# A change to a kernel

A Trainium2 kernel in Tile for eight cores. Each change is traced through the code before it is run; then its result is given, and at the end why.

## The reference

~~~python
import jax, jax.numpy as jnp
from jax import lax
import numpy as np
D_MODEL = 1024
BATCH = 1
SEQ = 1024
DEPTH = 1
MIX_WIDTH = D_MODEL
CONV_WIDTH = MIX_WIDTH // 2
CONV_GROUPS = 8
CONV_K = 3
RET_WIDTH = MIX_WIDTH - CONV_WIDTH
RET_HEADS = 4
RET_HEAD_DIM = RET_WIDTH // RET_HEADS
RET_CHUNK = 128
ROPE_BASE = 10000.0
D_FF = 4 * D_MODEL
NORM_EPS = 1e-6
IN_COLS = 3 * CONV_WIDTH + 4 * RET_WIDTH
kernel_name = "hymba_conv_retention_hybrid"
def rms_norm(x, g, eps=NORM_EPS):
    xf = x.astype(jnp.float32)
    y = xf * lax.rsqrt(jnp.mean(xf * xf, axis=-1, keepdims=True) + eps)
    return (y * g.astype(jnp.float32)).astype(x.dtype)
def group_rms_norm(x, g, n_groups, eps=NORM_EPS):
    shp = x.shape
    xg = x.reshape(shp[:-1] + (n_groups, shp[-1] // n_groups)).astype(jnp.float32)
    y = xg * lax.rsqrt(jnp.mean(xg * xg, axis=-1, keepdims=True) + eps)
    return (y.reshape(shp) * g.astype(jnp.float32)).astype(x.dtype)
def rotary(x, positions):
    half = x.shape[-1] // 2
    inv_freq = 1.0 / (ROPE_BASE ** (jnp.arange(half, dtype=jnp.float32) / half))
    ang = positions.astype(jnp.float32)[:, None] * inv_freq[None, :]
    cos = jnp.cos(ang)[None, :, None, :].astype(x.dtype)
    sin = jnp.sin(ang)[None, :, None, :].astype(x.dtype)
    x1, x2 = x[..., :half], x[..., half:]
    return jnp.concatenate([x1 * cos - x2 * sin, x2 * cos + x1 * sin], axis=-1)
def causal_dwconv3(u, w):
    up = jnp.pad(u, ((0, 0), (CONV_K - 1, 0), (0, 0)))
    s = u.shape[1]
    return up[:, 0:s] * w[0] + up[:, 1:s + 1] * w[1] + up[:, 2:s + 2] * w[2]
def chunkwise_retention(q, k, v):
    b, s, h, d = q.shape
    nc = s // RET_CHUNK
    dt = q.dtype
    to_chunks = lambda t: t.reshape(b, nc, RET_CHUNK, h, d).transpose(0, 3, 1, 2, 4)
    qc, kc, vc = to_chunks(q), to_chunks(k), to_chunks(v)
    log_gamma = jnp.log(1.0 - 2.0 ** (-5.0 - jnp.arange(h, dtype=jnp.float32)))
    idx = jnp.arange(RET_CHUNK, dtype=jnp.float32)
    diff = idx[:, None] - idx[None, :]
    intra_decay = jnp.where(diff[None] >= 0,
                            jnp.exp(log_gamma[:, None, None] * jnp.maximum(diff, 0.0)[None]),
                            0.0).astype(dt)
    zeta = jnp.exp(log_gamma[:, None] * (RET_CHUNK - 1 - idx)[None]).astype(dt)
    xi = jnp.exp(log_gamma[:, None] * (idx + 1.0)[None]).astype(dt)
    chunk_decay = jnp.exp(log_gamma * RET_CHUNK).astype(dt)
    scores = jnp.einsum('bhncd,bhnmd->bhncm', qc, kc) * intra_decay[None, :, None]
    o_intra = jnp.einsum('bhncm,bhnme->bhnce', scores, vc)
    kv = jnp.einsum('bhnmd,bhnme->nbhde', kc * zeta[None, :, None, :, None], vc)
    def step(state, kv_n):
        new_state = chunk_decay[None, :, None, None] * state + kv_n
        return new_state, state
    _, s_prev = lax.scan(step, jnp.zeros_like(kv[0]), kv)
    o_cross = jnp.einsum('bhncd,nbhde->bhnce', qc * xi[None, :, None, :, None], s_prev)
    o = o_intra + o_cross
    return o.transpose(0, 2, 3, 1, 4).reshape(b, s, h, d)
def hybrid_mixer(u, w_in, conv_w, conv_norm_g, ret_norm_g, w_out):
    b, s, _ = u.shape
    z = u @ w_in
    c0 = 3 * CONV_WIDTH
    cb, cc, ch = jnp.split(z[..., :c0], 3, axis=-1)
    rq, rk, rv, rg = jnp.split(z[..., c0:], 4, axis=-1)
    y_conv = cb * causal_dwconv3(cc * ch, conv_w)
    y_conv = group_rms_norm(y_conv, conv_norm_g, CONV_GROUPS)
    positions = jnp.arange(s)
    q = rotary(rq.reshape(b, s, RET_HEADS, RET_HEAD_DIM), positions)
    k = rotary(rk.reshape(b, s, RET_HEADS, RET_HEAD_DIM), positions) * (RET_HEAD_DIM ** -0.5)
    v = rv.reshape(b, s, RET_HEADS, RET_HEAD_DIM)
    o = chunkwise_retention(q, k, v).reshape(b, s, RET_WIDTH)
    y_ret = group_rms_norm(o, ret_norm_g, RET_HEADS) * jax.nn.silu(rg)
    return jnp.concatenate([y_conv, y_ret], axis=-1) @ w_out
def sq_relu_mlp(u, w_up, w_down):
    hdn = jax.nn.relu(u @ w_up)
    return (hdn * hdn) @ w_down
def setup_float32(seed: int = 0) -> dict:
    key = jax.random.key(0)
    ks = jax.random.split(key, 11)
    f32 = jnp.float32
    x = jax.random.normal(ks[0], (BATCH, SEQ, D_MODEL), f32)
    norm1_g = 1.0 + 0.05 * jax.random.normal(ks[1], (D_MODEL,), f32)
    w_in = jax.random.normal(ks[2], (D_MODEL, IN_COLS), f32) * D_MODEL ** -0.5
    conv_w = jax.random.normal(ks[3], (CONV_K, CONV_WIDTH), f32) * CONV_K ** -0.5
    conv_norm_g = 1.0 + 0.05 * jax.random.normal(ks[4], (CONV_WIDTH,), f32)
    ret_norm_g = 1.0 + 0.05 * jax.random.normal(ks[5], (RET_WIDTH,), f32)
    w_out = jax.random.normal(ks[6], (MIX_WIDTH, D_MODEL), f32) * MIX_WIDTH ** -0.5
    norm2_g = 1.0 + 0.05 * jax.random.normal(ks[7], (D_MODEL,), f32)
    w_up = jax.random.normal(ks[8], (D_MODEL, D_FF), f32) * D_MODEL ** -0.5
    w_down = jax.random.normal(ks[9], (D_FF, D_MODEL), f32) * D_FF ** -0.5
    final_norm_g = 1.0 + 0.05 * jax.random.normal(ks[10], (D_MODEL,), f32)
    return {"x": x, "norm1_g": norm1_g, "w_in": w_in, "conv_w": conv_w,
            "conv_norm_g": conv_norm_g, "ret_norm_g": ret_norm_g, "w_out": w_out,
            "norm2_g": norm2_g, "w_up": w_up, "w_down": w_down,
            "final_norm_g": final_norm_g}
def reference_float32(x, norm1_g, w_in, conv_w, conv_norm_g, ret_norm_g, w_out,
              norm2_g, w_up, w_down, final_norm_g):
    h = x
    for _ in range(DEPTH):
        h = h + hybrid_mixer(rms_norm(h, norm1_g), w_in, conv_w, conv_norm_g, ret_norm_g, w_out)
        h = h + sq_relu_mlp(rms_norm(h, norm2_g), w_up, w_down)
    return rms_norm(h, final_norm_g)
_drawn_inputs = setup_float32
def setup_float32(seed=0):
    import zlib
    import numpy as np
    out = dict(_drawn_inputs(seed))
    spreads = {}
    factors = {'ret_norm_g': 3.195, 'conv_norm_g': 2.812}
    for name, (base, spread) in spreads.items():
        noise = np.random.default_rng([zlib.crc32(name.encode()), seed]).standard_normal(out[name].shape)
        drawn = base * np.exp(spread * noise) if base else spread * noise
        out[name] = __import__('jax').numpy.asarray(drawn.astype(out[name].dtype))
    for name, factor in factors.items():
        out[name] = (out[name] * factor).astype(out[name].dtype)
    return out
def setup_inputs():
    return {k: jnp.asarray(v).astype(jnp.bfloat16) for k, v in setup_float32(0).items()}
def reference(**inputs):
    out = reference_float32(**{k: v.astype(jnp.float32) for k, v in inputs.items()})
    return jax.tree.map(lambda v: v.astype(jnp.bfloat16), out)
~~~

## The kernel

This version passes the check below. Lines that stand in the diff are not repeated here, as marked.

~~~python
import numpy as np
import ml_dtypes
from concourse import mybir, bass
from concourse.libnrt import PhysicalAddress, get_dma_mask_from_physical, logical_to_physical_core_id
from concourse.kernels.custom_comms.operand import DstId, remote_transfer
BF = mybir.dt.bfloat16
F32 = mybir.dt.float32
AF = mybir.ActivationFunctionType
ALU = mybir.AluOpType
ET = mybir.EngineType
# ... lines 11 to 16 stand in the diff
    }
def _tables():
    bf = lambda a: np.ascontiguousarray(a.astype(np.float32)).astype(ml_dtypes.bfloat16)
    ident = np.eye(128)
    swap = np.zeros((128, 128))
    for j in range(128):
        swap[(j + 64) % 128, j] = 1.0
    ones = np.full((128, 128), 1.0 / 128)
    blk = np.kron(np.eye(2), np.full((64, 64), 1.0 / 64))
    cst = bf(np.concatenate([ident, swap, ones, blk], axis=1))
    inv = 1.0 / (10000.0 ** (np.arange(64) / 64.0))
    cs = np.zeros((2, 128, 1024))
    for half in range(2):
        ang = inv[:, None] * (np.arange(512) + 512 * half)[None, :]
        cs[half, :, :512] = np.concatenate([np.cos(ang)] * 2, axis=0)
        cs[half, :, 512:] = np.concatenate([-np.sin(ang), np.sin(ang)], axis=0)
    dec = np.zeros((4, 128, 1024))
    zeta = np.zeros((4, 128, 4), np.float32)
    r = np.arange(512)
    for h in range(4):
        lg = np.log(1.0 - 2.0 ** (-5.0 - h))
        f = r[None, :] - np.arange(128)[:, None]
        dec[h, :, :512] = np.where(f >= 0, np.exp(lg * np.maximum(f, 0)), 0.0) * 128 ** -0.5
        dec[h, :, 512:] = np.exp(lg * (r + 1.0))[None, :]
        zeta[h] = (np.exp(lg * (511.0 - r)) * 128 ** -0.5).reshape(4, 128).T
    return cst, bf(cs.reshape(256, 1024)), bf(dec.reshape(512, 1024)), zeta.reshape(512, 4)
def _phys(lg, arm):
    return logical_to_physical_core_id(lg, arm.node_id_4, trn_type="TRN2")
def _engines(arm, targets):
    base = arm.logical % 128 - arm.logical % 8
    me = arm.pa.phys
    phs = [_phys(base + t, arm) for t in targets]
    legal = [get_dma_mask_from_physical(me, p) for p in phs]
    per = 16 // len(targets)
    order = sorted(range(len(targets)), key=lambda i: bin(legal[i]).count("1"))
    taken, masks = 0, [0] * len(targets)
    narrow = 0
    for l in legal:
        if bin(l).count("1") < 16:
            narrow |= l
    for i in order:
        free = legal[i] & ~taken
        pick = [e for e in range(16) if free >> e & 1 and not narrow >> e & 1]
        pick += [e for e in range(16) if free >> e & 1 and narrow >> e & 1]
        if bin(legal[i]).count("1") < 16:
            pick = [e for e in range(16) if free >> e & 1]
        pick = pick[:per]
        masks[i] = sum(1 << e for e in pick)
        taken |= masks[i]
    return [(PhysicalAddress.from_phys(p), m) for p, m in zip(phs, masks)]
def _xfer(pa, mask, sem, src, dst):
    return remote_transfer(dst_ids=[DstId(rid=pa.rid, pnc=pa.pnc)], dma_engine_mask=mask,
                           remote_sem=sem.sem, src=src, dst=dst)
def kernel(tc, ins, outs):
    nc = tc.nc
    out = outs[0][0]
    x = ins["x"][0]
    cst_np, cs_np, dec_np, zeta_np = _tables()
    cst_d = nc.inline_tensor(cst_np, name="cst_d")
    cs_d = nc.inline_tensor(cs_np, name="cs_d")
# ... lines 77 to 86 stand in the diff
        sin = sb.tile([128, 128], BF, name="sin")
# ... lines 88 to 207 stand in the diff
                PE.matmul(sw[:], lhsT=swap, rhs=zb[:], start=True, stop=True)
                a = sb.tile([128, 512], BF, name="ra" + nm, tag="ra")
                b = sb.tile([128, 512], BF, name="rb" + nm, tag="rb")
                r = sb.tile([128, 512], BF, name="rr" + nm)
                DVE.tensor_tensor(a[:], zb[:], cs[:, 0:512], ALU.mult)
# ... lines 213 to 219 stand in the diff
                    PE.matmul(zv[:, 128 * t:128 * t + 128], lhsT=xT[:, k, 128 * t:128 * t + 128], rhs=wz["v"][:, k, :],
                              start=(k == 0), stop=(k == 7))
            v = sb.tile([128, 4, 128], BF, name="v")
            ACT.copy(v[:].rearrange("p t e -> p (t e)"), zv[:])
            kt = bank("kt", BF, 1024)
            for t in range(4):
                PE.transpose(kt[:, 128 * t:128 * t + 128], kr[:, 128 * t:128 * t + 128], ident)
# ... lines 227 to 239 stand in the diff
            for i in range(4):
                n = 512 - 128 * i
                sc = bank(f"sc{i}")
                PE.matmul(sc[:, 0:n], lhsT=kr[:, 128 * i:128 * i + 128], rhs=qr[:, 128 * i:512], start=True, stop=True)
# ... lines 244 to 376 stand in the diff
~~~

## The check

Each version is built for the chip and then run in the instruction-level simulator with its race detector on. The run must end, and the outputs must be finite and agree with the reference within bounds. A version can fail by a data race, a semaphore race, a deadlock, NaN or inf, wrong values, a read of memory that it has not written, or a refusal by the build. The simulator fills memory that was never written with NaN and refuses most reads of bytes that still belong to an earlier tile. Tile gives a tile its slot at its first write; tiles of one tag take their slots in the order in which the code first writes them, while other ready work may be reordered; a deadlock over slots is found when the kernel is built. The race detector takes semaphore waits and drains, with what follows from them, as order. Queue order serves between TensorE's matmuls and transposes, except in the row-tile case below; on another engine it does not order a compute instruction's write after an earlier compute instruction's read, whatever the distance. It also counts as data races, when nothing orders them, two engines on one PSUM bank and 32-partition quadrant, reads included; two matmuls from different row tiles of one tiling mode into one bank and quadrant; and two Pool instructions in which different Q7 cores both read or both write the same 16 partitions, the cores being counted from each operand's start partition. A wait on an engine's compute instruction covers its earlier compute instructions. Most reads of SBUF or PSUM bytes last written under another tensor's name are refused, padding included.

## Change 1, to the kernel above

~~~diff
--- before.py
+++ after.py
@@ -11,6 +11,7 @@
 EPS = 1e-6
 def input_shard_spec():
     return {
+        "x": (None, "hbm", None),
         "w_up": (None, "hbm"),
         "w_down": (None, "hbm"),
         "final_norm_g": ("hbm",),
@@ -77,10 +78,22 @@
     dec_d = nc.inline_tensor(dec_np, name="dec_d")
     zeta_d = nc.inline_tensor(zeta_np, name="zeta_d")
     PE, ACT, DVE, POOL, SP = nc.tensor, nc.scalar, nc.vector, nc.gpsimd, nc.sync
+    SYNC = mybir.DependencyInfo(mybir.DependencyClass.Sync, mybir.DependencyReason.DATA)
     with tc.sbuf_pool(name="sb", bufs=1) as sb, tc.psum_pool(name="ps", bufs=8) as ps:
         def bank(name, dt=F32, w=512):
             return ps.tile([128, w], dt, name=name, tag="b")
+        flow = []
+        def bulk(out_, in_, depth=3, after=()):
+            d = SP.dma_start(out=out_, in_=in_)
+            if len(flow) >= depth:
+                tc.add_manual_dep(d.ins, flow[-depth].ins.name, SYNC, reason="pace")
+            for a in after:
+                tc.add_manual_dep(d.ins, a.ins.name, SYNC, reason="pace")
+            flow.append(d)
+            return d
         nc.scalar.preload_act_table_set("natural_log_exp_and_others")
+        g1r = sb.tile([1, 1024], BF, name="g1r")
+        ACT.dma_start(out=g1r[:], in_=ins["norm1_g"][:].rearrange("(a c) -> a c", a=1))
         cst = sb.tile([128, 512], BF, name="cst")
         ACT.dma_start(out=cst[:], in_=cst_d[:])
         ident, swap, ones, blk = (cst[:, 128 * i:128 * i + 128] for i in range(4))
@@ -88,120 +101,141 @@
         halo = sb.tile([128, 2], BF, name="halo")
         YR = sb.tile([128, 8, 128], BF, name="YR")
         YC = sb.tile([128, 8, 128], BF, name="YC")
-        hP = [sb.tile([128, 2, 4, 128], BF, name=f"hP{g}") for g in range(4)]
-        sqP = [sb.tile([128, 1], F32, name=f"sqP{s}") for s in range(2)]
-        gat = [sb.tile([128, 8, 512], BF, name=f"gat{s}") for s in range(2)]
-        POOL.memset(sin[:], 0.0)
-        POOL.memset(halo[:], 0.0)
+        xr = [sb.tile([128, 512], BF, name=f"xr{s}") for s in range(2)]
+        u2P = sb.tile([128, 4, 256], BF, name="u2P")
+        ss2P = sb.tile([128, 2], F32, name="ss2P")
+        hP = [sb.tile([128, 4, 256], BF, name=f"hP{g}") for g in range(4)]
+        PIECES = ((0, 0, 512), (1, 0, 256), (1, 256, 256))
+        gat = [sb.tile([128, 8, w + 2], BF, name=f"gat{i}") for i, (_, _, w) in enumerate(PIECES)]
+        DVE.memset(sin[:], 0.0)
+        DVE.memset(halo[:], 0.0)
         eps = sb.tile([128, 1], F32, name="eps")
-        POOL.memset(eps[:], EPS)
+        DVE.memset(eps[:], EPS)
+        one1 = sb.tile([1, 128], BF, name="one1")
+        DVE.memset(one1[:], 1.0)
+        warm = sb.tile([128, 512], BF, name="warm")
+        DVE.memset(warm[:], 0.0)
+        xq = [sb.tile([128, 2, 1024], BF, name=f"xq{i}", tag="big4", bufs=4) for i in range(2)]
+        xt = [xq[t // 2][:, t % 2, :] for t in range(4)]
+        for t in range(2):
+            SP.dma_start(out=xt[t], in_=x[128 * t:128 * t + 128, :])
         pid = SP.partition_id()
         half = SP.snap(pid % 2, min_val=0, max_val=1)
         head = SP.snap(pid // 2, min_val=0, max_val=3)
         hc = SP.snap(head * 128, min_val=0, max_val=384)
-        xtt = [sb.tile([128, 2, 1024], BF, name=f"xt{t}", tag="big4", bufs=4) for t in range(2)]
-        xt = [xtt[t // 2][:, t % 2, :] for t in range(4)]
-        for t in range(4):
-            SP.dma_start(out=xt[t], in_=x[bass.ds(half * 512 + t * 128, 128), :])
-        vec = sb.tile([21, 128], BF, name="vec")
-        ACT.dma_start(out=vec[0:8, :], in_=ins["norm1_g"][:].rearrange("(k p) -> k p", p=128))
-        g2v = ins["norm2_g"][:].rearrange("(k p) -> k p", p=128)
-        SP.dma_start(out=vec[8:12, :], in_=g2v[bass.ds(half * 4, 4), :])
-        SP.dma_start(out=vec[12:16, :], in_=g2v[bass.ds(4 - half * 4, 4), :])
-        SP.dma_start(out=vec[16:19, :], in_=ins["conv_w"][:, bass.ds(hc, 128)])
-        SP.dma_start(out=vec[19:20, :], in_=ins["conv_norm_g"][:].rearrange("(a c) -> a c", a=1)[:, bass.ds(hc, 128)])
-        SP.dma_start(out=vec[20:21, :], in_=ins["ret_norm_g"][:].rearrange("(a c) -> a c", a=1)[:, bass.ds(hc, 128)])
         win = ins["w_in"][:].rearrange("(k p) c -> p k c", p=128)
-        wz, big = {}, []
+        wz = {}
+        wpair = {}
+        def load_w(nm, j):
+            if nm in "kq":
+                wpair["v" if nm == "k" else "g"] = w2 = sb.tile([128, 2, 8, 128], BF, name="wz_" + nm, tag="big4", bufs=4)
+                wz[nm] = w2[:, 0]
+            elif nm in wpair:
+                wz[nm] = wpair[nm][:, 1]
+            else:
+                wz[nm] = sb.tile([128, 8, 128], BF, name="wz_" + nm)[:]
+            bulk(wz[nm], win[:, :, bass.ds(hc + j * 512, 128)])
+        load_w("k", 4)
+        for t in range(2, 4):
+            bulk(xt[t], x[128 * t:128 * t + 128, :])
+        vec = sb.tile([9, 128], BF, name="vec")
         cs = sb.tile([128, 1024], BF, name="cs")
         dec = sb.tile([128, 1024], BF, name="dec")
         zeta = sb.tile([128, 4], F32, name="zeta")
-        def load_w(nm, j):
-            if nm in "kq":
-                big.append(sb.tile([128, 2, 8, 128], BF, name="wz2" + nm, tag="big4", bufs=4))
-            if nm in "kvqg":
-                wz[nm] = big[-1][:, "kvqg".index(nm) % 2]
-            else:
-                wz[nm] = sb.tile([128, 8, 128], BF, name="wz_" + nm)[:]
-            SP.dma_start(out=wz[nm], in_=win[:, :, bass.ds(hc + j * 512, 128)])
-        load_w("k", 4)
-        SP.dma_start(out=cs[:], in_=cs_d[bass.ds(half * 128, 128), :])
+        load_w("v", 5)
+        bulk(cs[:], cs_d[bass.ds(half * 128, 128), :])
         SP.dma_start(out=zeta[:], in_=zeta_d[bass.ds(hc, 128), :])
-        load_w("v", 5)
         load_w("q", 3)
-        SP.dma_start(out=dec[:], in_=dec_d[bass.ds(hc, 128), :])
+        SP.dma_start(out=vec[0:4, :], in_=ins["norm2_g"][:].rearrange("(k p) -> k p", p=128)[bass.ds(half * 4, 4), :])
+        SP.dma_start(out=vec[4:7, :], in_=ins["conv_w"][:, bass.ds(hc, 128)])
+        SP.dma_start(out=vec[7:8, :], in_=ins["conv_norm_g"][:].rearrange("(a c) -> a c", a=1)[:, bass.ds(hc, 128)])
+        SP.dma_start(out=vec[8:9, :], in_=ins["ret_norm_g"][:].rearrange("(a c) -> a c", a=1)[:, bass.ds(hc, 128)])
         load_w("g", 6)
+        bulk(dec[:], dec_d[bass.ds(hc, 128), :])
         load_w("cc", 1)
         load_w("ch", 2)
         load_w("cb", 0)
-        wo = sb.tile([128, 8, 1024], BF, name="wo")
+        wo = sb.tile([128, 8, 512], BF, name="wo")
         wov = ins["w_out"][:].rearrange("(k p) c -> p k c", p=128)
-        for kk in (4, 6, 0, 2):
-            SP.dma_start(out=wo[:, kk:kk + 2, 0:512], in_=wov[:, kk:kk + 2, bass.ds(half * 512, 512)])
-            SP.dma_start(out=wo[:, kk:kk + 2, 512:1024], in_=wov[:, kk:kk + 2, bass.ds(512 - half * 512, 512)])
-        xr = [sb.tile([128, 1024], BF, name=f"xr{s}") for s in range(2)]
-        for s in range(2):
-            rows = bass.ds(hc + s * 512, 128)
-            SP.dma_start(out=xr[s][:, 0:512], in_=x[rows, bass.ds(half * 512, 512)])
-            SP.dma_start(out=xr[s][:, 512:1024], in_=x[rows, bass.ds(512 - half * 512, 512)])
-        xT = sb.tile([128, 8, 512], BF, name="xT", tag="big8")
+        for kk in (4, 0):
+            bulk(wo[:, kk:kk + 4, :], wov[:, kk:kk + 4, bass.ds(half * 512, 512)])
         gf = sb.tile([128, 512], BF, name="gf")
-        SP.dma_start(out=gf[:], in_=ins["final_norm_g"][:].rearrange("(a c) -> a c", a=1).broadcast_to([128, 512]))
         with tc.collective(
-            replica_groups=[list(range(8))], sems=12,
-            shared_outs=[sin[:], halo[:], YR[:], YC[:], *[t[:] for t in hP], *[t[:] for t in sqP], *[t[:] for t in gat]],
+            replica_groups=[list(range(8))], sems=14,
+            shared_outs=[t[:] for t in (sin, halo, YR, YC, *xr, u2P, ss2P, *hP, *gat)],
         ) as cc:
-            s_state, s_halo, s_yr, s_yc = cc.sems[0:4]
-            s_h, s_sq, s_gat = cc.sems[4:8], cc.sems[8:10], cc.sems[10:12]
-            def pair_send(pairs, sem, only_first=False):
+            s_state, s_halo, s_yr, s_yc, s_x, s_u, s_ss = cc.sems[0:7]
+            s_h, s_gat = cc.sems[7:11], cc.sems[11:14]
+            def pair_send(src, dst, sem, first_only=False):
                 for arm in tc.SwitchCoreId([ET.Pool], n=256):
                     me = arm.logical % 8
-                    if only_first and me % 2:
-                        cc.wait_inc(sem, 16, acquire=[d for _, d in pairs])
+                    if first_only and me % 2:
+                        cc.wait_inc(sem, 16, acquire=[dst])
                         continue
                     (pa, mask), = _engines(arm, [me ^ 1])
-                    cc.remote_dma_fused([_xfer(pa, mask, sem, pairs[0][0], pairs[0][1])])
-                if not only_first:
-                    cc.wait_inc(sem, 16, acquire=[d for _, d in pairs])
+                    cc.remote_dma_fused([_xfer(pa, mask, sem, src, dst)])
+                if not first_only:
+                    cc.wait_inc(sem, 16, acquire=[dst])
             def spread(src, dst, sem):
                 for arm in tc.SwitchCoreId([ET.Pool], n=256):
                     me = arm.logical % 8
-                    routes = _engines(arm, list(range(8)))
                     cc.remote_dma_fused([
                         _xfer(pa, mask, sem, src[:, 128 * (t // 2):128 * (t // 2) + 128], dst[:, me, :])
-                        for t, (pa, mask) in enumerate(routes)])
+                        for t, (pa, mask) in enumerate(_engines(arm, list(range(8))))])
                 cc.wait_inc(sem, 16, acquire=[dst[:]])
-            vps = bank("vps", BF, 1024)
-            PE.transpose(vps[:, 0:21], vec[:], cst[0:21, 0:21])
-            vt = sb.tile([128, 21], F32, name="vt")
-            DVE.tensor_copy(vt[:], vps[:, 0:21])
-            vtb = sb.tile([128, 16], BF, name="vtb")
-            DVE.tensor_copy(vtb[:], vps[:, 0:16])
-            def rms_rstd(dst, ss, n):
-                t = sb.tile([128, 1], F32, name="lnt", tag="lnt", bufs=4)
+            for arm in tc.SwitchCoreId([ET.Pool], n=256):
+                me = arm.logical % 8
+                targets = [me, me ^ 1]
+                cc.remote_dma_fused([
+                    _xfer(pa, mask, s_x, xt[me // 2][:, 512 * (t % 2):512 * (t % 2) + 512], xr[me % 2][:])
+                    for t, (pa, mask) in zip(targets, _engines(arm, targets))])
+            cc.wait_inc(s_x, 16, acquire=[xr[0][:], xr[1][:]])
+            wp = bank("wp")
+            for i in range(8):
+                PE.matmul(wp[:], lhsT=warm[:, 0:128], rhs=warm[:], start=True, stop=True)
+            g1b = sb.tile([128, 1024], BF, name="g1b")
+            for n in range(2):
+                gp = bank("gp")
+                PE.matmul(gp[:], lhsT=one1[:], rhs=g1r[:, 512 * n:512 * n + 512], start=True, stop=True)
+                DVE.tensor_copy(g1b[:, 512 * n:512 * n + 512], gp[:])
+            def rms_rstd(dst, ss, n, power=-0.5):
+                t = sb.tile(list(ss.shape), F32, name="lnt", tag="lnt", bufs=4)
                 ACT.activation(t[:], ss, AF.Ln, bias=eps[:], scale=1.0 / n)
-                ACT.activation(dst, t[:], AF.Exp, scale=-0.5)
+                ACT.activation(dst, t[:], AF.Exp, scale=power)
+            xT = sb.tile([128, 8, 512], BF, name="xT", tag="big8", bufs=1)
             for t in range(4):
-                junk = sb.tile([128, 1024], BF, name="junk", tag="junk", bufs=2)
+                junk = sb.tile([128, 1024], BF, name="junk", tag="t2", bufs=6)
                 ss = sb.tile([128, 1], F32, name="ss", tag="ss", bufs=4)
                 rs = sb.tile([128, 1], F32, name="rs", tag="rs", bufs=4)
                 ACT.activation(junk[:], xt[t], AF.Square, accum_out=ss[:])
+                xg = sb.tile([128, 1024], BF, name="xg", tag="t2", bufs=6)
+                POOL.tensor_tensor(xg[:], xt[t], g1b[:], ALU.mult)
                 rms_rstd(rs[:], ss[:], 1024)
-                xn = sb.tile([128, 1024], BF, name="xn", tag="xn", bufs=2)
-                DVE.tensor_scalar(xn[:], xt[t], rs[:], None, ALU.mult)
+                xn = sb.tile([128, 1024], BF, name="xn", tag="t2", bufs=6)
+                DVE.tensor_scalar(xn[:], xg[:], rs[:], None, ALU.mult)
                 tp = bank("tp", BF, 1024)
                 for k in range(8):
                     PE.transpose(tp[:, 128 * k:128 * k + 128], xn[:, 128 * k:128 * k + 128], ident)
-                DVE.tensor_tensor(
-                    xT[:, :, 128 * t:128 * t + 128], tp[:].rearrange("p (k r) -> p k r", k=8),
-                    vtb[:, 0:8].rearrange("p (k a) -> p k a", a=1).broadcast_to([128, 8, 128]), ALU.mult)
-            def z_tile(nm):
+                tv = tp[:].rearrange("p (k r) -> p k r", k=8)
+                if t < 2:
+                    DVE.tensor_copy(xT[:, :, 128 * t:128 * t + 128], tv)
+                else:
+                    DVE.tensor_copy(xT[:, 0:4, 128 * t:128 * t + 128], tv[:, 0:4, :])
+                    ACT.copy(xT[:, 4:8, 128 * t:128 * t + 128], tv[:, 4:8, :])
+            vps = bank("vps", BF, 1024)
+            PE.transpose(vps[:, 0:9], vec[:], cst[0:9, 0:9])
+            vt = sb.tile([128, 9], F32, name="vt")
+            ACT.copy(vt[:], vps[:, 0:9])
+            def z_tile(nm, parts=1):
                 z = bank("z" + nm)
-                for k in range(8):
-                    PE.matmul(z[:], lhsT=wz[nm][:, k, :], rhs=xT[:, k, :], start=(k == 0), stop=(k == 7))
+                w = 512 // parts
+                for i in range(parts):
+                    for k in range(8):
+                        PE.matmul(z[:, w * i:w * i + w], lhsT=wz[nm][:, k, :], rhs=xT[:, k, w * i:w * i + w],
+                                  start=(k == 0), stop=(k == 7))
                 return z
-            def rope(nm):
-                z = z_tile(nm)
+            def rope(nm, parts=1):
+                z = z_tile(nm, parts)
                 zb = sb.tile([128, 512], BF, name="zb" + nm, tag="zb")
                 ACT.copy(zb[:], z[:])
                 sw = bank("sw" + nm)
@@ -213,7 +247,7 @@
                 DVE.tensor_tensor(b[:], sw[:], cs[:, 512:1024], ALU.mult)
                 DVE.tensor_tensor(r[:], a[:], b[:], ALU.add)
                 return r
-            kr = rope("k")
+            kr = rope("k", 2)
             zv = bank("zv")
             for t in range(4):
                 for k in range(8):
@@ -227,13 +261,25 @@
             kz = sb.tile([128, 4, 128], BF, name="kz")
             DVE.tensor_tensor(kz[:], kt[:, 0:512].rearrange("p (t d) -> p t d", t=4),
                               zeta[:].rearrange("p (t a) -> p t a", a=1).broadcast_to([128, 4, 128]), ALU.mult)
+            zq_r = rope("q")
             st = bank("st")
             for t in range(4):
                 PE.matmul(st[:, 0:128], lhsT=kz[:, t, :], rhs=v[:, t, :], start=(t == 0), stop=(t == 3))
             sout = sb.tile([128, 128], BF, name="sout")
             ACT.copy(sout[:], st[:, 0:128])
-            pair_send([(sout[:], sin[:])], s_state, only_first=True)
-            qr = rope("q")
+            pair_send(sout[:], sin[:], s_state, first_only=True)
+            zg = z_tile("g")
+            f32t = lambda nm: sb.tile([128, 512], F32, name=nm, tag="f", bufs=4)
+            ga, ge, gl, gd = f32t("ga"), f32t("ge"), f32t("gl"), f32t("gd")
+            ACT.activation(ga[:], zg[:], AF.Abs)
+            ACT.activation(ge[:], ga[:], AF.Exp, scale=-1.0)
+            ACT.activation(gl[:], ge[:], AF.Ln, bias=1.0)
+            DVE.scalar_tensor_tensor(gd[:], zg[:], 0.0, gl[:], ALU.min, ALU.subtract)
+            gs = sb.tile([128, 512], BF, name="gs")
+            ACT.activation(gs[:], gd[:], AF.Exp)
+            sg = sb.tile([128, 512], BF, name="sg")
+            DVE.tensor_tensor(sg[:], zg[:], gs[:], ALU.mult)
+            qr = zq_r
             qx = sb.tile([128, 512], BF, name="qx")
             DVE.tensor_tensor(qx[:], qr[:], dec[:, 512:1024], ALU.mult)
             sm = []
@@ -244,133 +290,158 @@
                 m = sb.tile([128, n], BF, name=f"sm{i}")
                 DVE.tensor_tensor(m[:], sc[:, 0:n], dec[:, 0:n], ALU.mult)
                 sm.append(m)
-            zg = z_tile("g")
-            eg = sb.tile([128, 512], F32, name="eg", tag="f", bufs=3)
-            ACT.activation(eg[:], zg[:], AF.Exp, scale=-1.0)
-            eg1 = sb.tile([128, 512], F32, name="eg1", tag="f", bufs=3)
-            DVE.tensor_scalar(eg1[:], eg[:], 1.0, None, ALU.add)
-            sg0 = sb.tile([128, 512], F32, name="sg0", tag="f", bufs=3)
-            DVE.reciprocal(sg0[:], eg1[:])
-            sg = sb.tile([128, 512], BF, name="sg")
-            DVE.tensor_tensor(sg[:], zg[:], sg0[:], ALU.mult)
             o = bank("o")
             for i in range(4):
                 PE.matmul(o[:, 128 * i:512], lhsT=v[:, i, :], rhs=sm[i][:], start=(i == 0), stop=False)
             PE.matmul(o[:], lhsT=sin[:], rhs=qx[:], start=False, stop=True)
-            def group_rstd(src, mat, nm):
-                sq = sb.tile([128, 512], BF, name="sq" + nm)
-                ACT.activation(sq[:], src, AF.Square)
+            def group_rstd(dst, src, mat, nm, c0, w):
+                sq = sb.tile([128, w], BF, name="sq" + nm, tag="sqg", bufs=2)
+                ACT.activation(sq[:], src[:, c0:c0 + w], AF.Square)
                 ms = bank("ms" + nm)
-                PE.matmul(ms[:], lhsT=mat, rhs=sq[:], start=True, stop=True)
-                l = sb.tile([128, 512], F32, name="l" + nm, tag="f", bufs=3)
-                ACT.activation(l[:], ms[:], AF.Ln, bias=eps[:])
-                r = sb.tile([128, 512], BF, name="r" + nm)
-                ACT.activation(r[:], l[:], AF.Exp, scale=-0.5)
-                return r
-            rr = group_rstd(o[:], ones, "r")
+                PE.matmul(ms[:, 0:w], lhsT=mat, rhs=sq[:], start=True, stop=True)
+                l = sb.tile([128, w], F32, name="l" + nm, tag="lg", bufs=2)
+                ACT.activation(l[:], ms[:, 0:w], AF.Ln, bias=eps[:])
+                ACT.activation(dst[:, c0:c0 + w], l[:], AF.Exp, scale=-0.5)
+            rr = sb.tile([128, 512], BF, name="rr")
+            group_rstd(rr, o, ones, "r", 0, 512)
             yr0 = sb.tile([128, 512], BF, name="yr0")
-            DVE.scalar_tensor_tensor(yr0[:], o[:], vt[:, 20:21], rr[:], ALU.mult, ALU.mult)
+            DVE.scalar_tensor_tensor(yr0[:], o[:], vt[:, 8:9], rr[:], ALU.mult, ALU.mult)
             yr = sb.tile([128, 512], BF, name="yr")
-            DVE.tensor_tensor(yr[:], yr0[:], sg[:], ALU.mult)
-            spread(yr, YR, s_yr)
+            yr_i = DVE.tensor_tensor(yr[:], yr0[:], sg[:], ALU.mult)
             zcc = z_tile("cc")
-            ccb = sb.tile([128, 512], F32, name="ccb", tag="f", bufs=3)
+            ccb = f32t("ccb")
             ACT.copy(ccb[:], zcc[:])
             zch = z_tile("ch")
             u = sb.tile([128, 514], BF, name="u")
             DVE.tensor_tensor(u[:, 2:514], zch[:], ccb[:], ALU.mult)
             uh = sb.tile([128, 2], BF, name="uh")
             DVE.tensor_copy(uh[:], u[:, 512:514])
-            pair_send([(uh[:], halo[:])], s_halo, only_first=True)
+            pair_send(uh[:], halo[:], s_halo, first_only=True)
+            spread(yr, YR, s_yr)
             DVE.tensor_copy(u[:, 0:2], halo[:])
             c1 = sb.tile([128, 512], BF, name="c1")
             c2 = sb.tile([128, 512], BF, name="c2")
-            c3 = sb.tile([128, 512], BF, name="c3", tag="c1")
-            DVE.tensor_scalar(c1[:], u[:, 2:514], vt[:, 18:19], None, ALU.mult)
-            DVE.scalar_tensor_tensor(c2[:], u[:, 1:513], vt[:, 17:18], c1[:], ALU.mult, ALU.add)
-            DVE.scalar_tensor_tensor(c3[:], u[:, 0:512], vt[:, 16:17], c2[:], ALU.mult, ALU.add)
-            zcb = z_tile("cb")
+            c3 = sb.tile([128, 512], BF, name="c3")
+            DVE.tensor_scalar(c1[:], u[:, 2:514], vt[:, 6:7], None, ALU.mult)
+            DVE.scalar_tensor_tensor(c2[:], u[:, 1:513], vt[:, 5:6], c1[:], ALU.mult, ALU.add)
+            DVE.scalar_tensor_tensor(c3[:], u[:, 0:512], vt[:, 4:5], c2[:], ALU.mult, ALU.add)
             yc0 = sb.tile([128, 512], BF, name="yc0")
-            DVE.tensor_tensor(yc0[:], zcb[:], c3[:], ALU.mult)
-            rc = group_rstd(yc0[:], blk, "c")
+            rc = sb.tile([128, 512], BF, name="rc")
             yc = sb.tile([128, 512], BF, name="yc")
-            DVE.scalar_tensor_tensor(yc[:], yc0[:], vt[:, 19:20], rc[:], ALU.mult, ALU.mult)
+            zcb = [bank("zcb0"), bank("zcb1")]
+            for i in range(2):
+                for k in range(8):
+                    PE.matmul(zcb[i][:, 0:256], lhsT=wz["cb"][:, k, :], rhs=xT[:, k, 256 * i:256 * i + 256], start=(k == 0), stop=(k == 7))
+            for i in range(2):
+                c = slice(256 * i, 256 * i + 256)
+                DVE.tensor_tensor(yc0[:, c], zcb[i][:, 0:256], c3[:, c], ALU.mult)
+                group_rstd(rc, yc0, blk, f"c{i}", 256 * i, 256)
+                yc_i = DVE.scalar_tensor_tensor(yc[:, c], yc0[:, c], vt[:, 7:8], rc[:, c], ALU.mult, ALU.mult)
             spread(yc, YC, s_yc)
-            wu = [sb.tile([128, 8, 512], BF, name=f"wu{g}", tag="big8" if g == 3 else f"wu{g}") for g in range(4)]
+            wu = [sb.tile([128, 8, 512], BF, name=f"wu{g}", tag="big8" if g == 3 else f"wu{g}", bufs=1) for g in range(4)]
             wuv = ins["w_up"][:].rearrange("(k p) c -> p k c", p=128)
             for g in range(4):
-                SP.dma_start(out=wu[g][:, 0:4, :], in_=wuv[:, bass.ds(half * 4, 4), 512 * g:512 * g + 512])
-                SP.dma_start(out=wu[g][:, 4:8, :], in_=wuv[:, bass.ds(4 - half * 4, 4), 512 * g:512 * g + 512])
+                bulk(wu[g][:, 0:4, :], wuv[:, bass.ds(half * 4, 4), 512 * g:512 * g + 512])
+                bulk(wu[g][:, 4:8, :], wuv[:, bass.ds(4 - half * 4, 4), 512 * g:512 * g + 512])
             wdv = ins["w_down"][:].rearrange("(f p) c -> p f c", p=128)
             wd = [sb.tile([128, 4, 512], BF, name=f"wd{i}", tag="big4" if i >= 4 else f"wd{i}", bufs=4 if i >= 4 else 1) for i in range(8)]
-            for i in range(4):
-                SP.dma_start(out=wd[i][:], in_=wdv[:, bass.ds(half * 16 + 4 * i, 4), :])
-            for i in range(4):
-                SP.dma_start(out=wd[4 + i][:], in_=wdv[:, bass.ds(16 - half * 16 + 4 * i, 4), :])
-            hres = [sb.tile([128, 1024], F32, name=f"hres{s}") for s in range(2)]
-            u2T = sb.tile([128, 2, 8, 128], BF, name="u2T")
-            po = [[bank(f"po{s}{n}") for n in range(2)] for s in range(2)]
-            for src, k0, first in ((YR, 4, True), (YC, 0, False)):
+            for i in range(8):
+                off = half * 16 + 4 * i if i < 4 else 16 - half * 16 + 4 * (i - 4)
+                bulk(wd[i][:], wdv[:, bass.ds(off, 4), :])
+            SP.dma_start(out=gf[:], in_=ins["final_norm_g"][:].rearrange("(a c) -> a c", a=1).broadcast_to([128, 512]))
+            po = [bank(f"po{i}") for i in range(4)]
+            pc = lambda c: po[c][:, 0:256]
+            for c in range(4):
+                for h in range(4):
+                    PE.matmul(pc(c), lhsT=wo[:, 4 + h, 128 * c:128 * c + 128], rhs=YR[:, 2 * h:2 * h + 2, :], start=(h == 0), stop=False)
                 for s in range(2):
-                    for n in range(2):
-                        for h in range(4):
-                            PE.matmul(po[s][n][:], lhsT=src[:, 2 * h + s, :], rhs=wo[:, k0 + h, 512 * n:512 * n + 512],
-                                      start=(first and h == 0), stop=(not first and h == 3))
+                    PE.matmul(pc(c)[:, 128 * s:128 * s + 128], lhsT=xr[s][:, 128 * c:128 * c + 128], rhs=ident, start=False, stop=False)
+            hb = sb.tile([128, 4, 256], BF, name="hb")
+            u2 = sb.tile([128, 4, 256], BF, name="u2")
+            for c in range(4):
+                for h in range(4):
+                    PE.matmul(pc(c), lhsT=wo[:, h, 128 * c:128 * c + 128], rhs=YC[:, 2 * h:2 * h + 2, :], start=False, stop=(h == 3))
+                DVE.tensor_scalar(u2[:, c, :], pc(c), vt[:, c:c + 1], None, ALU.mult)
+                ACT.copy(hb[:, c, :], pc(c))
+            pair_send(u2[:], u2P[:], s_u)
+            hO = [sb.tile([128, 4, 256], BF, name=f"hO{g}", tag="t2", bufs=6) for g in range(4)]
+            pu = {}
+            def up(b, ks):
+                if b not in pu:
+                    pu[b] = bank("pu")
+                for j in range(2):
+                    f = 256 * (b % 2) + 128 * j
+                    for k in ks:
+                        PE.matmul(pu[b][:, 256 * j:256 * j + 256], lhsT=wu[b // 2][:, k, f:f + 128],
+                                  rhs=(u2 if k < 4 else u2P)[:, k % 4, :], start=(k == 0 and j == 0), stop=(k == 7 and j == 1))
+            def relu2(b):
+                rl = sb.tile([128, 512], BF, name="rl", tag="rl", bufs=3)
+                ACT.activation(rl[:], pu[b][:], AF.Relu)
+                j = 2 * (b % 2)
+                DVE.tensor_tensor(hO[b // 2][:, j:j + 2, :].rearrange("p j r -> p (j r)"), rl[:], rl[:], ALU.mult)
+                if b % 2:
+                    pair_send(hO[b // 2][:], hP[b // 2][:], s_h[b // 2])
+            for b in range(4):
+                up(b, range(4))
+            hT = bank("hT", BF, 1024)
             for s in range(2):
-                for n in range(2):
-                    DVE.tensor_tensor(hres[s][:, 512 * n:512 * n + 512], po[s][n][:], xr[s][:, 512 * n:512 * n + 512], ALU.add)
-                junk2 = sb.tile([128, 1024], BF, name="junk2", tag="junk", bufs=2)
-                ss2 = sb.tile([128, 1], F32, name="ss2", tag="ss", bufs=4)
-                rs2 = sb.tile([128, 1], F32, name="rs2", tag="rs", bufs=4)
-                ACT.activation(junk2[:], hres[s][:], AF.Square, accum_out=ss2[:])
-                rms_rstd(rs2[:], ss2[:], 1024)
-                un = sb.tile([128, 1024], BF, name="un", tag="xn", bufs=2)
-                DVE.tensor_scalar(un[:], hres[s][:], rs2[:], None, ALU.mult)
-                tp2 = bank("tp2", BF, 1024)
-                for k in range(8):
-                    PE.transpose(tp2[:, 128 * k:128 * k + 128], un[:, 128 * k:128 * k + 128], ident)
-                DVE.tensor_tensor(u2T[:, s, :, :], tp2[:].rearrange("p (k r) -> p k r", k=8),
-                                  vtb[:, 8:16].rearrange("p (k a) -> p k a", a=1).broadcast_to([128, 8, 128]), ALU.mult)
-            hO = [sb.tile([128, 2, 4, 128], BF, name=f"hO{g}") for g in range(4)]
-            for g, s in ((0, 0), (1, 0), (0, 1), (1, 1), (2, 0), (2, 1), (3, 0), (3, 1)):
-                pu = bank("pu")
-                for j in range(4):
-                    for k in range(8):
-                        PE.matmul(pu[:, 128 * j:128 * j + 128], lhsT=wu[g][:, k, 128 * j:128 * j + 128], rhs=u2T[:, s, k, :],
-                                  start=(k == 0), stop=(k == 7))
-                rl = sb.tile([128, 512], BF, name="rl", tag="rl", bufs=3)
-                ACT.activation(rl[:], pu[:], AF.Relu)
-                DVE.tensor_tensor(hO[g][:, s, :, :].rearrange("p j r -> p (j r)"), rl[:], rl[:], ALU.mult)
-                if s == 1:
-                    pair_send([(hO[g][:], hP[g][:])], s_h[g])
+                for c in range(4):
+                    PE.transpose(hT[:, 512 * s + 128 * c:512 * s + 128 * c + 128], hb[:, c, 128 * s:128 * s + 128], ident)
+            for b in range(4):
+                up(b, range(4, 8))
+                relu2(b)
+            hres = sb.tile([128, 1024], BF, name="hres")
+            DVE.tensor_copy(hres[:], hT[:])
+            ss2 = sb.tile([128, 2], F32, name="ss2")
             for s in range(2):
+                junk2 = sb.tile([128, 512], BF, name="junk2", tag="junk", bufs=2)
+                ACT.activation(junk2[:], hres[:, 512 * s:512 * s + 512], AF.Square, accum_out=ss2[:, s:s + 1])
+            pair_send(ss2[:], ss2P[:], s_ss)
+            tot2 = sb.tile([128, 2], F32, name="tot2")
+            DVE.tensor_tensor(tot2[:], ss2[:], ss2P[:], ALU.add)
+            r2 = sb.tile([128, 2], F32, name="r2")
+            rms_rstd(r2[:], tot2[:], 1024, power=-1.0)
+            for b in range(4, 8):
+                up(b, range(8))
+                relu2(b)
+            fin = [ET.Pool, ET.SP, ET.Activation, ET.DVE]
+            for i, (s, c0, w) in enumerate(PIECES):
                 pd = bank("pd")
-                for i in range(8):
-                    src = hO[i] if i < 4 else hP[i - 4]
+                for f in range(8):
+                    src = hO[f] if f < 4 else hP[f - 4]
                     for j in range(4):
-                        PE.matmul(pd[:], lhsT=src[:, s, j, :], rhs=wd[i][:, j, :], start=(i == 0 and j == 0), stop=(i == 7 and j == 3))
-                hf = sb.tile([128, 512], F32, name=f"hf{s}")
-                DVE.tensor_tensor(hf[:], pd[:], hres[s][:, 0:512], ALU.add)
+                        PE.matmul(pd[:, 0:w], lhsT=src[:, j, 128 * s:128 * s + 128], rhs=wd[f][:, j, c0:c0 + w],
+                                  start=(f == 0 and j == 0), stop=(f == 7 and j == 3))
+                hf = sb.tile([128, w], F32, name=f"hf{i}")
+                DVE.scalar_tensor_tensor(hf[:], pd[:, 0:w], r2[:, s:s + 1], hres[:, 512 * s + c0:512 * s + c0 + w], ALU.mult, ALU.add)
+                fo = sb.tile([128, w + 2], BF, name=f"fo{i}")
                 junk3 = sb.tile([128, 512], BF, name="junk3", tag="junk", bufs=2)
-                sq = sb.tile([128, 1], F32, name=f"sqO{s}")
-                ACT.activation(junk3[:], hf[:], AF.Square, accum_out=sq[:])
-                pair_send([(sq[:], sqP[s][:])], s_sq[s])
-                tot = sb.tile([128, 1], F32, name="tot", tag="ss", bufs=4)
-                DVE.tensor_tensor(tot[:], sq[:], sqP[s][:], ALU.add)
-                rs3 = sb.tile([128, 1], F32, name="rs3", tag="rs", bufs=4)
-                rms_rstd(rs3[:], tot[:], 1024)
-                fo = sb.tile([128, 512], BF, name=f"fo{s}")
-                DVE.scalar_tensor_tensor(fo[:], hf[:], rs3[:], gf[:], ALU.mult, ALU.mult)
-                for arm in tc.SwitchCoreId([ET.Pool, ET.SP], n=256):
+                ACT.activation(junk3[:, 0:w], hf[:], AF.Square, accum_out=fo[:, w:w + 2].bitcast(F32))
+                DVE.tensor_tensor(fo[:, 0:w], hf[:], gf[:, c0:c0 + w], ALU.mult)
+                for arm in tc.SwitchCoreId([ET.Pool], n=256):
                     me = arm.logical % 8
+                    (pa, mask), = _engines(arm, [0])
+                    e = [q for q in range(16) if mask >> q & 1][:8]
+                    cc.remote_dma_fused([_xfer(pa, sum(1 << q for q in e), s_gat[i], fo[:], gat[i][:, me, :])])
                     if me == 0:
-                        cc.wait_inc(s_gat[s], sum(8 if r < 4 else 8 for r in range(1, 8)), acquire=[gat[s][:]])
-                        SP.dma_start(out=out[512 * s:512 * s + 128, 0:512], in_=fo[:])
-                        SP.dma_start(out=out[512 * s:512 * s + 128, 512:1024], in_=gat[s][:, 1, :])
-                        for p in range(1, 4):
-                            SP.dma_start(out=out[512 * s + 128 * p:512 * s + 128 * p + 128, :].rearrange("r (m c) -> r m c", m=2),
-                                         in_=gat[s][:, 2 * p:2 * p + 2, :])
-                    else:
-                        (pa, mask), = _engines(arm, [0])
-                        e = [i for i in range(16) if mask >> i & 1][:8]
-                        cc.remote_dma_fused([_xfer(pa, sum(1 << i for i in e), s_gat[s], fo[:], gat[s][:, me, :])])
+                        cc.wait_inc(s_gat[i], 64, acquire=[gat[i][:]])
+                if i == 1:
+                    continue
+                have = [gat[0]] if i == 0 else [gat[1], gat[2]]
+                for arm in tc.SwitchCoreId(fin, n=256):
+                    if arm.logical % 8:
+                        continue
+                    sums = [g[:, :, w:w + 2].bitcast(F32).rearrange("p (r m) a -> p r (m a)", m=2) for g in have]
+                    t4 = sb.tile([128, 4], F32, name="t4", tag="t4", bufs=2)
+                    col = lambda a, m: a[:, :, m]
+                    DVE.tensor_tensor(t4[:], col(sums[0], 0), col(sums[0], 1), ALU.add)
+                    for m in range(2 if len(sums) > 1 else 0):
+                        DVE.tensor_tensor(t4[:], t4[:], col(sums[1], m), ALU.add)
+                    r4 = sb.tile([128, 4], F32, name="r4", tag="r4", bufs=2)
+                    rms_rstd(r4[:], t4[:], 1024)
+                    for p in range(4):
+                        ft = sb.tile([128, 2, 512], BF, name="ft", tag="f", bufs=4)
+                        for j, g in enumerate(have):
+                            DVE.tensor_scalar(ft[:, :, w * j:w * j + w] if len(have) > 1 else ft[:],
+                                              g[:, 2 * p:2 * p + 2, 0:w], r4[:, p:p + 1], None, ALU.mult)
+                        SP.dma_start(out=out[512 * s + 128 * p:512 * s + 128 * p + 128, :].rearrange("r (m c) -> r m c", m=2), in_=ft[:])
~~~

### Trace

1. Hunks in order.
 - Spec: `x` gains `(None, "hbm", None)`.
 - Prologue: `bulk` pacing with `flow`; row `g1r`.
 - Tiles: `xr`, `u2P`, `ss2P`, `hP` as [128,4,256], three `gat` of width w+2; memsets move to DVE; `xq` in tag `big4`.
 - Loads: `wpair`, `vec` with 9 rows, `wo` [128,8,512].
 - Collective: 14 semaphores, an x exchange on `s_x`, warm matmuls, `g1b`, tag `t2` with 6 slots, split `xT` copies.
 - Mixer: q rope before `st`; log-sigmoid gate; `group_rstd` by slices; `zcb` in two banks.
 - Tail: transposed `po`, `u2`, `up`/`relu2`, `r2` with power -1, three `PIECES`, final scaling on core 0.

2. x rows. Does `x[128*t:...]` for t 0..3 still name the right rows? `w_up` and `w_down` use the same "hbm" split, and the passing code pairs it with `pid % 2`. Axis 1 split in two gives 512 rows for `half`, equal to the old `half * 512 + t * 128`. Consistent.

3. Residual. The old `xr[s]` held rows `hc + s*512`, with own columns first. Now core me sends `xt[me // 2]`, global rows 512·(me%2)+128·(me//2), columns `512 * (t % 2)`, to targets me and me^1, into `xr[me % 2]`. For core 5: xr[0] comes from core 4 (rows 256..383), xr[1] from itself (rows 768..895), columns 512..1023. `per = 16 // 2 = 8`, so two arrivals make 16, as `wait_inc(s_x, 16)` asks.

4. Pool queue. Can the early `s_x` wait block itself? The senders need the `xt` loads on SP, and those wait on nothing from Pool. Later order is s_state, s_halo, s_yr, s_yc, s_u, s_h0, s_h1, s_ss, s_h2, s_h3, then the three `s_gat`, the same on every core. Even cores send state and halo and do not wait. No circle shows.

5. Tag `big4`: xq0, xq1, wz_k (k, v), wz_q (q, g) fill four slots of 4096 bytes; wd4..wd7 reuse them. The x exchange reads xq by remote DMA. Is wd4's load ordered after that read? Tile's release depends on all accessors, and the remote transfer is one, named as `src`. Earlier sources were untagged, so this is new; how the release takes a remote read's end is not printed. No printed line shows a missing dependency.

6. Pacing. `add_manual_dep(d.ins, flow[-depth].ins.name, SYNC)` ties a load to the third earlier one. wu3 waits for xT (tag `big8`) to be read by `zcb`; its weights are loaded before it in SP order. The vec, wo and cs loads also precede. No cycle.

7. Norm 1. `gp` is one1ᵀ·g1r with K=1, both on partition 0, so g1b is g1 on all rows. xg = x·g1 on Pool, all SBUF; xn = xg·rs. Tag `t2`: junk, xg, xn per trip, 6 slots for two trips. The `tp` bank is read by DVE and ACT for t≥2; Tile serializes same-bank pairs.

8. vec rows: 0..3 norm2, 4..6 conv, 7 conv norm, 8 ret norm. Uses: `vt[:, 6:7]` on u[2:], 5 on u[1:], 4 on u[0:], 7 in yc, 8 in yr0, c in u2. All match.

9. Gate: ge=exp(-|z|), gl=ln(1+ge), gd=min(z,0)-gl, exp gives sigmoid. Finite for every z. Abs, Exp and Ln fit the preloaded set: the Trainium skill says cheap functions such as abs fill every set.

10. k rope in two parts: the second `start` clears the bank's bits, not data; the first 256 columns are complete already. Values stay.

11. `po`: start at h=0 over 256 columns; xr matmuls add xrᵀ into 128-column parts whose bits are set; YC adds later, still without start. `YR[:, 2 * h:2 * h + 2, :]` puts s=0 then s=1, 256 columns, with a 3-D rhs against a 2-D output of equal count; the printed lines show no rule against it.

12. `up`. Does `start=(k == 0 and j == 0)` spoil j=1? The bank's bits are cleared by j=0's first matmul; j=1's first matmul finds its columns clear and overwrites. The second call, k 4..7, finds set bits and adds. The Trainium skill's PSUM page gives exactly this idiom for disjoint columns in a bank.

13. PSUM slots. At the tail: po0..3 and pu0..3 are eight; hT is ninth and takes a po slot once u2 and hb have read it. Those reads depend on YC, as well as YR, `xr`, `wo` and, for u2, `vt`, not on pu or hT. No cycle over eight.

14. MLP algebra: u2 = h·g2 without rstd; relu² scales by rstd², and r2 = exp(-ln(mean+eps)) is that. ss2 covers own 512 columns, ss2P the partner's. hres[:, 512s+128c] comes from hb's transpose, rows 128s, so `r2[:, s:s + 1]` fits pd's rows. relu2 writes hO[b//2] blocks 2(b%2)+j, matching wu columns and wd[g] block j; hP matches wd[4..7].

15. Final pieces. fo has w+2 columns; the fp32 sum sits at byte 2w (1024 or 512), aligned; gat rows step 1028 or 516 bytes, also multiples of 4. `_engines(arm, [0])` with 8 engines from all eight cores gives 64, core 0 included. `sums` is [128,4,2]; t4 adds m=0,1 of piece 0, or four columns of pieces 1 and 2. ft takes g[:, 2p:2p+2, 0:w], both halves, and lands through `(m c)`. Slot use: ft needs 2048 bytes in tag `f`, same as the fp32 tiles. Waits for gat1 precede i=2's read.

16. Tiles made inside an arm (t4, r4, lnt, ft) are new; reads there follow writes on Tile's own dependencies. Who writes gat, u2P, ss2P, hP, xr first? Remote DMAs, each followed by a wait with `acquire` of that tile.

17. Weighing: values, counts and slots all close. The riskiest new access is wd4's load over xq after a remote read, closed by Tile's release over all accessors; second are tiles allocated in the `fin` arm. With no certain fault, the forecast is that it passes.

Verdict before the run: it passes the check (chance of passing: 69 in 100).

### Result

The version produced NaN or inf.

~~~text
concourse.bass_interp.WorkerFailure: Worker process crashed during simulation: 2 (exit code 1), 3 (exit code 1), 4 (exit code 1), 6 (exit code 1), 8 (exit code 1)
Worker 2 raised bass_rust.NonfiniteError: fo0_3635 has 3 nan elements, 0.004559824902723736%
(The other workers' errors are in this exception's `raised`, and on stderr.)
~~~

## Trying a fix

The message names worker 2 and `fo0_3635`: 3 NaN elements, 0.0045598 percent. 3 / 65792 gives that figure, and 65792 is 128 × 514, so all of `fo0` was read as BF. Columns 512 and 513 hold one fp32 sum, put there by the change's `accum_out=fo[:, w:w + 2].bitcast(F32)`. The low half of a finite fp32 can be a bf16 NaN pattern, and the transfer of `fo[:]` reads it so. The repair must make both ends of the transfer fp32. Typing `fo` and `gat` as F32, with BF views only over the values, serves all three pieces and keeps bytes and counts.

~~~diff
--- before.py
+++ after.py
@@ -107,5 +107,5 @@
         hP = [sb.tile([128, 4, 256], BF, name=f"hP{g}") for g in range(4)]
         PIECES = ((0, 0, 512), (1, 0, 256), (1, 256, 256))
-        gat = [sb.tile([128, 8, w + 2], BF, name=f"gat{i}") for i, (_, _, w) in enumerate(PIECES)]
+        gat = [sb.tile([128, 8, w // 2 + 1], F32, name=f"gat{i}") for i, (_, _, w) in enumerate(PIECES)]
         DVE.memset(sin[:], 0.0)
         DVE.memset(halo[:], 0.0)
@@ -415,8 +415,8 @@
                 hf = sb.tile([128, w], F32, name=f"hf{i}")
                 DVE.scalar_tensor_tensor(hf[:], pd[:, 0:w], r2[:, s:s + 1], hres[:, 512 * s + c0:512 * s + c0 + w], ALU.mult, ALU.add)
-                fo = sb.tile([128, w + 2], BF, name=f"fo{i}")
+                fo = sb.tile([128, w // 2 + 1], F32, name=f"fo{i}")
                 junk3 = sb.tile([128, 512], BF, name="junk3", tag="junk", bufs=2)
-                ACT.activation(junk3[:, 0:w], hf[:], AF.Square, accum_out=fo[:, w:w + 2].bitcast(F32))
-                DVE.tensor_tensor(fo[:, 0:w], hf[:], gf[:, c0:c0 + w], ALU.mult)
+                ACT.activation(junk3[:, 0:w], hf[:], AF.Square, accum_out=fo[:, w // 2:w // 2 + 1])
+                DVE.tensor_tensor(fo[:, 0:w // 2].bitcast(BF), hf[:], gf[:, c0:c0 + w], ALU.mult)
                 for arm in tc.SwitchCoreId([ET.Pool], n=256):
                     me = arm.logical % 8
@@ -432,5 +432,5 @@
                     if arm.logical % 8:
                         continue
-                    sums = [g[:, :, w:w + 2].bitcast(F32).rearrange("p (r m) a -> p r (m a)", m=2) for g in have]
+                    sums = [g[:, :, w // 2:w // 2 + 1].rearrange("p (r m) a -> p r (m a)", m=2) for g in have]
                     t4 = sb.tile([128, 4], F32, name="t4", tag="t4", bufs=2)
                     col = lambda a, m: a[:, :, m]
@@ -444,4 +444,4 @@
                         for j, g in enumerate(have):
                             DVE.tensor_scalar(ft[:, :, w * j:w * j + w] if len(have) > 1 else ft[:],
-                                              g[:, 2 * p:2 * p + 2, 0:w], r4[:, p:p + 1], None, ALU.mult)
+                                              g[:, 2 * p:2 * p + 2, 0:w // 2].bitcast(BF), r4[:, p:p + 1], None, ALU.mult)
                         SP.dma_start(out=out[512 * s + 128 * p:512 * s + 128 * p + 128, :].rearrange("r (m c) -> r m c", m=2), in_=ft[:])
~~~

Read as fp32, a pair of finite bf16 values is finite, because its odd column supplies the exponent, and the last word is the sum itself. Widths stay 1028 and 516 bytes per row, and the arrivals stay at 64. The new risk is a bitcast from F32 to BF on a slice, where only the other direction stood before. Faults in the arms after the gather, which this message may have hidden, weigh more. Chance of passing: 77 in 100.

The patched version passed the check.

The run confirms that the packed sums tripped the check, and it shows no second fault; the patched version was not run on a chip. The patch only quiets the check: the same bytes travel in the same order, and nothing is given up. "The repair must make both ends of the transfer fp32" is too strong: sending the sum from an F32 tile of its own, as the code before the change did, would also serve. No hunk was tested alone.

## Why change 1 failed

A bf16 element with an all-ones exponent field is NaN or inf, and arbitrary fp32 low bits fill that field about once in 256. The check fails either value. Before the change each sum travelled in its own F32 tile, `sqO` to `sqP`, and `fo` held values only.

On a chip only the checker objects: the transfer has equal dtypes at both ends, the sum is read as fp32, and the outputs come from columns `0:w`.

The trace in hindsight. Step 15 went wrong. It says "the fp32 sum sits at byte 2w (1024 or 512), aligned" and checks alignment, counts and columns, but never asks what the four bytes look like as BF, the dtype of the view `fo[:]` through which the transfer reads them.

The printed code showed the danger, though the check's text does not say under which dtype a transfer is tested: a BF tile, `.bitcast(F32)` on its last two columns, then `fo[:]` sent whole into a BF `gat`, under a check that fails NaN or inf. The low half of an fp32 is close to random, and eight cores times 384 low halves, 128 rows in each of the three pieces, give 3072 chances at about 1/256.

Step 9 looked at finiteness only in the gate's arithmetic, and step 17's "values, counts and slots all close" carried the gap into the forecast.

Step 4 also treats `wait_inc` as a point where the Pool queue waits. By default it executes nothing and holds no engine; later accesses to the `acquire` buffers wait.

To carry over. When a change packs an fp32 value into a bf16 tile through a bitcast, check how each half reads as bf16 wherever those bytes are read or sent through a bf16 view, because this simulator flags a low half that looks like NaN in such a read. Packing finite bf16 pairs into an fp32 tile does not have that problem.
